# A change to a kernel

A Trainium2 kernel in raw Bass. Each change is traced through the code before it is run; then its result is given, and at the end why.

## The inputs

From the reference program:

~~~python
D_MODEL = 2048
BATCH = 1
SEQ = 256
DEPTH = 2
N_DIFF_HEADS = 4
DIFF_HEAD_DIM = 128
DIFF_V_DIM = 2 * DIFF_HEAD_DIM
N_DIFF_MAPS = 2 * N_DIFF_HEADS
Q_BLOCK = 128
N_RET_HEADS = 4
RET_KEY_DIM = 256
RET_V_DIM = 256
RET_CHUNK = 128
ROPE_BASE = 10000.0
NUM_BUCKETS = 32
MAX_DISTANCE = 128
POOL_WINDOWS = (2, 4, 8, 16)
N_POOL_GROUPS = 4
POOL_GROUP_DIM = D_MODEL // N_POOL_GROUPS
D_FF = 5632
CONV_WIDTH = 3
EPS = 1e-6
NEG_INF = -1e30
DIFF_QK_WIDTH = N_DIFF_HEADS * 2 * DIFF_HEAD_DIM
DIFF_V_WIDTH = N_DIFF_HEADS * DIFF_V_DIM
RET_QK_WIDTH = N_RET_HEADS * RET_KEY_DIM
RET_V_WIDTH = N_RET_HEADS * RET_V_DIM
IN_SPLITS = (DIFF_QK_WIDTH, DIFF_QK_WIDTH, DIFF_V_WIDTH,
             RET_QK_WIDTH, RET_QK_WIDTH, RET_V_WIDTH, RET_V_WIDTH)
IN_WIDTH = sum(IN_SPLITS)
MIX_WIDTH = DIFF_V_WIDTH + RET_V_WIDTH
N_PAR_LAYERS = (DEPTH + 1) // 2
N_POOL_LAYERS = DEPTH // 2
kernel_name = "hybrid_diffattn_retention_pool_convffn"
_drawn_inputs = setup_inputs
def setup_inputs(seed: int = 0) -> dict:
    key = jax.random.key(seed)
    ks = jax.random.split(key, 20)
    f32 = jnp.float32
    nrm = lambda k, shape, s: jax.random.normal(k, shape, f32) * s
    return {
        "x": nrm(ks[0], (BATCH, SEQ, D_MODEL), 1.0),
        "rel_bias": nrm(ks[1], (NUM_BUCKETS, N_DIFF_MAPS), 0.5),
        "mix_norm": 1.0 + nrm(ks[2], (DEPTH, D_MODEL), 0.02),
        "ffn_norm": 1.0 + nrm(ks[3], (DEPTH, D_MODEL), 0.02),
        "final_norm": 1.0 + nrm(ks[4], (D_MODEL,), 0.02),
        "w_in": nrm(ks[5], (N_PAR_LAYERS, D_MODEL, IN_WIDTH), D_MODEL ** -0.5),
        "w_out": nrm(ks[6], (N_PAR_LAYERS, MIX_WIDTH, D_MODEL), MIX_WIDTH ** -0.5),
        "lam_q1": nrm(ks[7], (N_PAR_LAYERS, DIFF_HEAD_DIM), 0.1),
        "lam_k1": nrm(ks[8], (N_PAR_LAYERS, DIFF_HEAD_DIM), 0.1),
        "lam_q2": nrm(ks[9], (N_PAR_LAYERS, DIFF_HEAD_DIM), 0.1),
        "lam_k2": nrm(ks[10], (N_PAR_LAYERS, DIFF_HEAD_DIM), 0.1),
        "diff_subln": 1.0 + nrm(ks[11], (N_PAR_LAYERS, DIFF_V_DIM), 0.02),
        "pool_w": nrm(ks[12], (N_POOL_LAYERS, N_POOL_GROUPS, POOL_GROUP_DIM, POOL_GROUP_DIM), POOL_GROUP_DIM ** -0.5),
        "pool_scale": 1.0 + nrm(ks[13], (N_POOL_LAYERS, D_MODEL), 0.02),
        "w_up": nrm(ks[14], (DEPTH, D_MODEL, 2 * D_FF), D_MODEL ** -0.5),
        "conv_w": nrm(ks[15], (DEPTH, CONV_WIDTH, 2 * D_FF), CONV_WIDTH ** -0.5),
        "conv_b": nrm(ks[16], (DEPTH, 2 * D_FF), 0.01),
        "w_down": nrm(ks[17], (DEPTH, D_FF, D_MODEL), D_FF ** -0.5),
    }
def setup_inputs(seed=0):
    import zlib
    import numpy as np
    out = dict(_drawn_inputs(seed))
    spreads = {}
    factors = {'ffn_norm': 3.319,
     'final_norm': 2.865,
     'lam_k1': 3.146,
     'lam_q2': 3.07,
     'diff_subln': 5.341,
     'pool_scale': 4.934,
     'conv_b': 6.905}
    for name, (base, spread) in spreads.items():
        noise = np.random.default_rng([zlib.crc32(name.encode()), seed]).standard_normal(out[name].shape)
        drawn = base * np.exp(spread * noise) if base else spread * noise
        out[name] = __import__('jax').numpy.asarray(drawn.astype(out[name].dtype))
    for name, factor in factors.items():
        out[name] = (out[name] * factor).astype(out[name].dtype)
    return out
~~~

## The kernel

This version passes the check below. Parts that the changes do not touch are left out, as marked.

~~~python
import math
from contextlib import ExitStack
import concourse.bass as bass
from concourse import mybir
ALU = mybir.AluOpType
ACT = mybir.ActivationFunctionType
AX = mybir.AxisListType
F32 = mybir.dt.float32
F32R = mybir.dt.float32r
P = 128
EPS = 1e-6
LAM_INIT = 0.8 - 0.6 * math.exp(-0.3 * 0)
POOL_WINDOWS = (2, 4, 8, 16)
RAW_SLOTS = 4
KT = 4
def trunk_kernel(nc, xT, rel_bias, norm_g, w_in, w_out, lam, subln, pool_w, pool_scale,
                 w_up, conv, w_down, bucket_onehot, rot_cos, rot_sin, decay, pool_matrix, ident_in, flip_in, outT):
    D, S = xT.shape
# ... lines 19 to 22 left out
    COLS = KT * P
    PAIRS = FF // COLS
    DN_UNITS = FF // COLS
    DN_GROUPS = D // COLS
    UP_UNITS = D // COLS
    BD = rel_bias.shape[1]
    NB = rel_bias.shape[0]
# ... lines 30 to 36 stand in the diff
    HALF = COLS // 2
    ACCS = [(G, 2 * half, 4 * G + 2 * half, 2) for G, (_, kind) in enumerate(GROUPS) if kind == "f" for half in range(2)]
    ACCS += [(G, 0, 4 * G, 4) for G, (_, kind) in enumerate(GROUPS) if kind != "f"]
# ... lines 40 to 46 stand in the diff
    U_UP = [U_OUT + 16, 0]
    U_DN = [U_UP[0] + 8 * PAIRS, 0]
    U_POOL = U_DN[0] + DN_UNITS * DN_GROUPS
    U_UP[1] = U_POOL + 4
    U_DN[1] = U_UP[1] + 8 * PAIRS
    G_OUT = ACC_OUT[-1]
    G_UP = [G_OUT + 4, 0]
    G_DN = [G_UP[0] + 2 * PAIRS, 0]
# ... lines 55 to 65 left out
    H_BASE = [0, DT, 2 * DT, 3 * DT]
    NORM_COLS = [slice(0, S + 2), slice(0, S), slice(S, S + 2), slice(0, S), slice(0, S)]
    SQ_GROUPS = [4, 4, 3, 4, 3]
    SQ_ADDS = [5, 5, 7, 5, 4]
    SQ_BASE = [sum(SQ_ADDS[:n]) for n in range(6)]
# ... lines 71 to 76 stand in the diff
    NEAR = [P + w for w in POOL_WINDOWS]
    ctx = ExitStack()
    with ctx:
        mixer = ExitStack()
        def sb(name, shape, dt=F32, stack=ctx):
            return stack.enter_context(nc.sbuf_tensor(name, shape, dt))
# ... lines 83 to 85 left out
        hi = sb("hi", [P, KT, COLS], F32R)
        lo = sb("lo", [P, KT, COLS], F32R)
# ... lines 88 to 99 left out
        with mixer:
            qb = [sb(f"q{i}", [P, 4, S], stack=mixer) for i in range(2)]
# ... lines 102 to 104 left out
            heads = sb("heads", [P, 8, S], stack=mixer)
            mixed = sb("mixed", [P, DT, 2 * S], F32R, stack=mixer)
            ssq = sb("ssq", [P, 4, S], stack=mixer)
# ... lines 108 to 116 left out
            onehot = sb("onehot", [NB + 1, SPAN], stack=mixer)
# ... lines 118 to 136 left out
        yv = sb("yv", [P, 4, S])
        yg = sb("yg", [P, 4, S])
        z_of = [t.rearrange("p (t k) s -> p t (k s)", t=2) for t in (yv, yg, u, yv)]
        ps = ctx.enter_context(nc.psum_tensor("ps", [P, 8, 512], F32))
        def sem(name):
            return ctx.enter_context(nc.semaphore(name))
# ... lines 143 to 146 left out
        c_in = sem("c_in")
# ... lines 148 to 151 left out
        w_used = sem("w_used")
        evacuated = sem("evacuated")
# ... lines 154 to 161 left out
        rstd_ready = sem("rstd_ready")
# ... lines 163 to 190 left out
        head_rms = sem("head_rms")
        head_rstd = sem("head_rstd")
# ... lines 193 to 199 left out
        m_first = sem("m_first")
        m_in = [sem(f"m_in{i}") for i in range(4)]
        x_turned = sem("x_turned")
        half_in = sem("half_in")
        rows_turned = sem("rows_turned")
# ... lines 205 to 210 stand in the diff
        y0 = sem("y0")
        y1 = sem("y1")
        y2 = sem("y2")
        silu_done = sem("silu_done")
# ... lines 215 to 225 left out
        token_rstd = sem("token_rstd")
        rstd_mm = sem("rstd_mm")
        rstd_copied = sem("rstd_copied")
        out_ready = sem("out_ready")
# ... lines 230 to 235 stand in the diff
        quads_m = qb[1][:, :, :].rearrange("p q e -> p (q e)")
        rstd_b = rstd[:, 0:S]
        rstd_2 = rstd_b.unsqueeze(1).to_broadcast([P, 2, S])
        rstd_4 = rstd_b.unsqueeze(1).to_broadcast([P, 4, S])
        def acc_banks(i):
            return ps[:, 2 * (i % 2):2 * (i % 2) + 2, :]
        def by_block(view):
            return view.rearrange("p t (b s) -> p t b s", b=2)
        def mirrored(view):
            return by_block(view)[:, :, :, ::-1]
        def acc_out(i):
            G, t, _, _ = ACCS[i]
            return gate[:, 4 * (G - 12) + t:4 * (G - 12) + t + 2, :]
        def wide_bank(G):
            return 4 - 4 * (G % 2)
# ... lines 251 to 256 left out
        def _(sp):
            def unit(view, k0, cols, u, slot, first):
                if first is not None:
                    sp.wait_ge(lo_done, first)
                sp.dma_start(raw[:, slot], view[:, k0:k0 + KT, cols]).then_inc(raw_full[slot], 16)
# ... lines 262 to 265 left out
            def move_quads(n):
                for k, G in enumerate(QUAD_GROUPS):
                    if n == 4 * G + 8:
                        sp.wait_ge(rows_turned, k + 1)
                        for b in range(4):
                            for q in range(4):
                                sp.dma_start(quads_u[q * TURN:(q + 1) * TURN, b * S:(b + 1) * S],
                                             turned_u[b * TURN:(b + 1) * TURN, q * S:(q + 1) * S]).then_inc(quad_there[b], 16)
            win = tiles(w_in[0])
            for n in range(U_OUT):
                c, kind = GROUPS[n // 4]
                move_quads(n)
                if kind == "f":
                    c += HALF * (n % 4 // 2)
                    sp.wait_ge(lo_done, KT * (n - 3))
# ... lines 281 to 286 stand in the diff
                if n < 2:
                    for kt in range(KT):
                        t = 4 * n + kt
                        if t:
                            sp.dma_start(x[:, t], tiles(xT)[:, t]).then_inc(x_piece(n, kt), 16)
                        sp.dma_start(raw[:, n, kt], win[:, t, c:c + COLS]).then_inc(w_piece(n, kt), 16)
                        if not t:
                            sp.dma_start(x[:, t], tiles(xT)[:, t]).then_inc(x_piece(n, kt), 16)
                    continue
                if n < 4:
                    sp.dma_start(x[:, 4 * n:4 * n + 4], tiles(xT)[:, 4 * n:4 * n + 4]).then_inc(x_in[n], 16)
                unit(win, 4 * (n % 4), slice(c, c + COLS), n, n % 4, KT * (n - 3) if n >= 4 else None)
                if n == 4:
                    for dst, src in CONSTS:
                        sp.dma_start(dst, src).then_inc(c_in, 16)
            wout = tiles(w_out[0])
            for n in range(16):
                g = n // 4
                if n in (8, 12):
                    sp.wait_ge(m_turned, n // 4 - 1)
                    for b in range(4):
                        for q in range(4):
                            sp.dma_start(quads_m[q * TURN:(q + 1) * TURN, b * S:(b + 1) * S],
                                         turned_m[b * TURN:(b + 1) * TURN, q * S:(q + 1) * S]).then_inc(m_in[b], 16)
                move_quads(U_OUT + n)
                unit(wout, 4 * (n % 4), slice(g * COLS, (g + 1) * COLS), U_OUT + n, n % 4, KT * (U_OUT + n - 3))
            for l in range(DEPTH):
                if l == 1:
                    for g in range(4):
                        unit(tiles(pool_w[0, g]), 0, slice(0, COLS), U_POOL + g, g, free_at(U_POOL, g))
# ... lines 317 to 323 left out
                sp.wait_ge(evacuated, G_UP[l] + 1)
                for b in range(4):
                    for q in range(4):
                        sp.dma_start(quads_v[q * TURN:(q + 1) * TURN, b * S:(b + 1) * S],
                                     turned_v[b * TURN:(b + 1) * TURN, q * S:(q + 1) * S]).then_inc(v_there[b], 16)
# ... lines 329 to 335 left out
            sp.wait_ge(out_ready, 1)
            sp.dma_start(out_k[:, 4:6], x[:, 4:6]).then_inc(out_done, 16)
            sp.wait_ge(out_ready, 3)
            sp.dma_start(out_k[:, 8:12], x[:, 8:12]).then_inc(out_done, 16)
            sp.wait_ge(out_pool, 1)
            sp.dma_start(out_k[:, 0:4], x[:, 0:4]).then_inc(out_done, 16)
            sp.wait_ge(out_ready, 5)
            sp.dma_start(out_k[:, 14:16], x[:, 14:16]).then_inc(out_done, 16)
            sp.wait_ge(out_done, 16 * 6)
        @block.tensor
        def _(pe):
            def wide_unit(n, base, bank, first, last, moving, ready=None, in_rows=None):
                for kt in range(KT):
# ... lines 349 to 358 left out
                    if in_rows is None or kt in in_rows:
                        for row in (0, 2):
# ... lines 361 to 363 left out
                            mm = narrow(row + 1)
                    else:
                        for m in range(4):
                            wide(m)
                            mm = narrow(m)
# ... lines 369 to 371 left out
            def last_unit(n, bank, spare_bank):
                def moving(kt):
                    return act[:, KT * (DN_UNITS - 1) + kt, :]
                def wide(kt, m):
                    pe.matmul(ps[:, bank + m, :], hi[:, kt, m * P:(m + 1) * P], moving(kt), start=False, stop=False,
                              skip_group_check=True)
# ... lines 378 to 380 left out
                def folded(kt):
# ... lines 382 to 384 left out
                    return pe.matmul(out, lo[:, kt, c], moving(kt)[:, 0:S], start=False, stop=kt == KT - 1,
                                     skip_group_check=True)
# ... lines 387 to 393 left out
                pe.wait_ge(evacuated, G_DN[1] + 3)
# ... lines 395 to 403 left out
                for kt in range(1, KT):
                    mm = folded(kt)
                mm.then_inc(tail_mm, 1)
            def final_mean(bank):
                pe.wait_ge(sq_folded, 1)
                for i in range(4):
                    if i:
                        pe.wait_ge(sq_ready, 4 * 4 + 4 + i)
                    part = sqt[:, i, :] if i else sqacc[:, 0, :]
                    for t in range(2):
                        mm = pe.matmul(ps[:, bank, t:t + 1], part[:, t * P:(t + 1) * P], ones[:, 0:1],
                                       start=i == 0 and t == 0, stop=i == 3, skip_group_check=True)
                mm.then_inc(mean_mm, 1)
                pe.wait_ge(token_rstd, 1)
                for copy in range(2):
                    for t in range(2):
                        mm = pe.matmul(ps[:, bank + 1 + copy, t * P:(t + 1) * P], rms[:, 2 + t:3 + t].to_broadcast([P, P]),
                                       ident[:, :], start=t == 0, stop=True, skip_group_check=True)
                    mm.then_inc(rstd_mm, 1)
            def half_unit(n, acc, first, last, j):
                for kt in range(KT):
                    pe.wait_ge(lo_done, KT * n + kt + 1)
                    for a in range(2):
                        mv = h[:, 8 * j + 2 * kt + a, :]
                        for m in range(2):
                            c = slice(a * HALF + m * P, a * HALF + (m + 1) * P)
                            pe.matmul(acc[:, m, :], hi[:, kt, c], mv, start=first and kt == 0 and a == 0, stop=False,
                                      skip_group_check=True)
                        for m in range(2):
                            c = slice(a * HALF + m * P, a * HALF + (m + 1) * P)
# ... lines 434 to 455 stand in the diff
                    pe.wait_ge(lo_done, base + KT * n + kt + 1)
                    if ready is not None:
                        ready(kt)
                    for t in range(2):
                        xh = src[:, KT * j + kt, t * P:(t + 1) * P]
                        xl = src[:, KT * j + kt, S + t * P:S + (t + 1) * P]
                        pe.matmul(acc[:, t, :], xh, hi[:, kt, :], start=first and kt == 0, stop=False,
                                  skip_group_check=True)
                        pe.matmul(acc[:, t, :], xh, lo[:, kt, :], start=False, stop=False, skip_group_check=True)
                        mm = pe.matmul(acc[:, t, :], xl, hi[:, kt, :], start=False, stop=last and kt == KT - 1,
                                       skip_group_check=True)
                    mm.then_inc(w_used, 1)
            def sum_squares(n, bank):
                pe.wait_ge(sq_added, SQ_BASE[n + 1])
                if n != 2:
                    mm = pe.matmul(ps[:, bank, 0:S], ones[:, :], sqacc[:, 0, :], start=True, stop=True,
                                   skip_group_check=True)
                if n in (0, 2):
                    for t in range(2):
                        mm = pe.matmul(ps[:, bank, S + t:S + t + 1], sqacc[:, 0, t * P:(t + 1) * P], ones[:, 0:1],
                                       start=n == 2 and t == 0, stop=True, skip_group_check=True)
                mm.then_inc(norm_sum, 1)
            def scores(a):
                pe.wait_ge(evacuated, 5 * (a // 2) + 4)
# ... lines 480 to 485 left out
                q, k = qb[a // 2], kb[a // 2]
                for m in range(2):
                    t = 2 * (a % 2) + m
                    pe.matmul(ps[:, 4 + m, 0:S], q[:, t, P:2 * P], k[:, t, :], start=True, stop=True,
                              skip_group_check=True)
                    mm = pe.matmul(ps[:, 4 + m, S:S + P], q[:, t, 0:P], k[:, t, 0:P], start=False, stop=True,
                                   skip_group_check=True)
                mm.then_inc(score_mm, 1)
            def turn(a):
# ... lines 495 to 497 left out
                for c in range(3):
                    mm = pe.matmul(ps[:, 6, c * P:(c + 1) * P], am[:, c * P:(c + 1) * P], flip[:, :], start=c == 0,
                                   stop=True, skip_group_check=True)
                mm.then_inc(turned, 1)
            def attend(a):
                pe.wait_ge(turned_sb, a + 1)
                pe.wait_ge(evacuated, 5 * (a // 2) + 5)
# ... lines 505 to 507 left out
                for t in range(2):
                    c = slice((a % 2) * HEAD_V + t * P, (a % 2) * HEAD_V + (t + 1) * P)
                    o = ps[:, 7, t * S:(t + 1) * S]
                    pe.matmul(o[:, 0:P], v[:, 0, c], amT[:, 2 * P:3 * P], start=t == 0, stop=True,
                              skip_group_check=True)
                    pe.matmul(o[:, P:2 * P], v[:, 0, c], amT[:, 0:P], start=False, stop=False, skip_group_check=True)
                    mm = pe.matmul(o[:, P:2 * P], v[:, 1, c], amT[:, P:2 * P], start=False, stop=True,
                                   skip_group_check=True)
                mm.then_inc(head_mm, 1)
            def head_squares(n):
# ... lines 518 to 522 left out
                pe.matmul(ps[:, 6, 0:S], ones[:, :], sqo[:, 0, :], start=True, stop=True,
                          skip_group_check=True).then_inc(ssq_mm, 1)
            def ret_scores(r):
# ... lines 526 to 530 left out
                q, k = qb[r // 2], kb[r // 2]
                for t in range(2):
                    i = 2 * (r % 2) + t
                    pe.matmul(ps[:, 4, 0:S], k[:, i, 0:P], q[:, i, :], start=t == 0, stop=t == 1,
                              skip_group_check=True)
                    mm = pe.matmul(ps[:, 4, S:S + P], k[:, i, P:2 * P], q[:, i, P:2 * P], start=False, stop=t == 1,
                                   skip_group_check=True)
                mm.then_inc(rscore_mm, 1)
            def retain(r):
                pe.wait_ge(decayed, 2 * (r + 1))
                pe.wait_ge(evacuated, 10 + 5 * (r // 2) + 5)
                pe.wait_ge(head_kept, 2 * (4 + r))
                v = vb[r // 2]
                for t in range(2):
                    c = slice((r % 2) * HEAD_V + t * P, (r % 2) * HEAD_V + (t + 1) * P)
                    o = ps[:, 7, t * S:(t + 1) * S]
                    pe.matmul(o, v[:, 0, c], sc[:, 0, 0:S], start=t == 0, stop=False, skip_group_check=True)
                    mm = pe.matmul(o[:, P:2 * P], v[:, 1, c], sc[:, 0, S:S + P], start=False, stop=True,
                                   skip_group_check=True)
                mm.then_inc(head_mm, 1)
# ... lines 551 to 554 left out
                pe.wait_ge(lam_prod, 1)
                pe.matmul(ps[:, 5, 0:2], ones[:, :], lamp[:, 0:2], start=True, stop=True).then_inc(lam_sum, 1)
            for n in range(U_OUT):
                G, j = divmod(n, 4)
                if n in ACC_AT:
# ... lines 560 to 573 stand in the diff
                for a, at in enumerate(ATTN_START):
                    if n == at:
                        scores(a)
                    if n == at + 2:
                        turn(a)
                    if n == at + 3:
                        attend(a)
                    if n == at + 4:
                        head_squares(a)
                for r, at in enumerate(RET_START):
                    if n == at:
                        ret_scores(r)
                    if n == at + 1:
                        retain(r)
                    if n == at + 2:
                        head_squares(4 + r)
            for g in range(4):
                G = G_OUT + g
                pe.wait_ge(evacuated, G - 1)
# ... lines 593 to 595 left out
                for j in range(4):
                    def mixed_tile(kt, j=j):
                        pe.wait_ge(mix_lo, (KT * j + kt) // 2 + 1)
                    if g < 2:
                        token_unit(U_OUT + 4 * g + j, ps[:, wide_bank(G):wide_bank(G) + 2, :], j == 0, j == 3, j,
                                   mixed_tile if g == 0 else None, mixed)
                    else:
                        wide_unit(U_OUT + 4 * g + j, 0, wide_bank(G), j == 0, j == 3, lambda kt: mixed[:, KT * j + kt, :],
                                  None, opening(j))
            for l in range(DEPTH):
                if l == 1:
                    def pool_tokens(g):
# ... lines 608 to 611 left out
                        for m in range(4):
                            c = slice(m * P, (m + 1) * P)
                            out = ps[:, b + m // 2, (m % 2) * S:(m % 2 + 1) * S]
                            pe.matmul(out[:, 0:NEAR[g]], z[:, 0, c], pool_m[:, g, 0:NEAR[g]], start=m % 2 == 0, stop=False,
                                      skip_group_check=True)
                            mm = pe.matmul(out[:, P:2 * P], z[:, 1, c], pool_m[:, g, S:S + P], start=False, stop=True,
                                           skip_group_check=True)
                        mm.then_inc(pooled_mm, 1)
                    for g in range(4):
                        if g == 0:
                            pe.wait_ge(evacuated, G_POOL - 1)
                        if g == 2:
                            pe.wait_ge(evacuated, G_POOL)
# ... lines 625 to 634 left out
                def up(i, first):
                    for gt in range(2):
                        G = G_UP[l] + gt
# ... lines 638 to 651 left out
                for g in range(DN_GROUPS):
                    G = G_DN[l] + g
# ... lines 654 to 665 left out
        def _(sc_e):
            a_ = nc.scalar
# ... lines 668 to 693 left out
            def square(n, g):
# ... lines 695 to 698 left out
                dst = sqt if g else sqacc
                a_.activation(dst[:, :, :], x[:, 4 * g:4 * g + 4, :], ACT.Square).then_inc(sq_ready, 1)
            def root(n, bank):
                sc_e.wait_ge(norm_sum, n + 1)
                w = NORM_COLS[n]
                a_.activation(rms[:, w], ps[:, bank, w], ACT.Sqrt, scale=1.0 / D, bias=eps[:, :]).then_inc(rms_done, 1)
# ... lines 705 to 711 left out
            def keep_turned(a):
# ... lines 713 to 715 left out
                a_.activation(amT[:, :], ps[:, 6, 0:384], ACT.Copy).then_inc(turned_sb, 1)
            def keep_head(n):
# ... lines 718 to 721 left out
                a_.activation(heads[:, 2 * i:2 * i + 2, :], ps[:, 7, :].rearrange("p (t s) -> p t s", t=2),
                              ACT.Copy).then_inc(head_kept, 1)
# ... lines 724 to 727 left out
            def head_root(lo_h, hi_h):
                sc_e.wait_ge(ssq_kept, hi_h)
                c = slice(lo_h % 4, lo_h % 4 + hi_h - lo_h)
                a_.activation(ssq[:, c, :], ssq[:, c, :], ACT.Sqrt, scale=1.0 / HEAD_V, bias=eps[:, :]).then_inc(head_rms, 1)
            def first_half_in(i):
                _, _, n, units = ACCS[i]
                sc_e.wait_ge(w_used, KT * (n + units))
                a_.activation(acc_out(i), acc_banks(i)[:, :, 0:S], ACT.Copy).then_inc(half_in, 1)
            def ret_gate(g):
                sc_e.wait_ge(evacuated, G_OUT - 1 + g)
                a_.activation(gate[:, 4 * g:4 * g + 4, :], gate[:, 4 * g:4 * g + 4, :], ACT.Silu).then_inc(gated_r, 1)
            def mixed_hi(n):
                sc_e.wait_ge(mix_f32, 2 * (n + 1))
                a_.activation(mixed[:, 2 * n:2 * n + 2, 0:S], mt[:, :, :], ACT.Copy).then_inc(mix_hi, 1)
            sc_e.dma_start(gains[:, :, :], norm_g).then_inc(g_in, 16)
            sc_e.wait_ge(setup, 2)
            a_.activation(spare[:, :], eps[:, :], ACT.Copy)
            for n in range(2):
                for kt in range(KT):
# ... lines 747 to 750 left out
                    if n:
                        sc_e.wait_ge(w_used, kt + 1)
                    a_.activation(hi[:, kt, :], raw[:, n, kt, :], ACT.Copy).then_inc(hi_done, 1)
# ... lines 754 to 756 left out
                        h_one(n, kt, 0)
            for n in range(2, 4):
                sc_e.wait_ge(x_in[n], 16)
                h_one(n, 0, 0)
# ... lines 761 to 766 stand in the diff
                        square(0, 1)
                    if n == 6:
                        square(0, 3)
                    if n in (8, 33, 54):
                        a_.activation(spare[:, :], eps[:, :], ACT.Exp if n == 8 else ACT.Sqrt if n == 33 else ACT.Silu)
                    if n == 9:
                        sc_e.wait_ge(lam_sum, 1)
                        a_.activation(lamp[:, 2:4], ps[:, 5, 0:2], ACT.Exp).then_inc(lam_exp, 1)
                    for a, at in enumerate(ATTN_START):
                        if n == at + 2:
# ... lines 777 to 793 stand in the diff
                if n - 1 in ACC_END and GROUPS[(n - 1) // 4][1] == "f":
                    first_half_in(ACC_END[n - 1])
                if n == 7:
                    root(0, 7)
                    sc_e.wait_ge(strip_mm, 1)
                    a_.activation(strip, ps[0:BD, 4, 0:SPAN], ACT.Copy).then_inc(strip_sb, 1)
# ... lines 800 to 805 left out
                for a, at in enumerate(ATTN_START):
                    if n == at + 3:
                        keep_turned(a)
                    if n == at + 4:
                        keep_head(a)
                for r, at in enumerate(RET_START):
                    if n == at + 2:
# ... lines 813 to 819 left out
            def beside_out(n):
                def between(kt):
                    if n == 1 and kt == 1:
                        ret_gate(1)
                    if n == 1 and kt == 2:
                        mixed_hi(5)
# ... lines 826 to 849 left out
            def rows_away(Gv):
                sc_e.wait_ge(evacuated, Gv + 1)
# ... lines 852 to 1007 left out
        def _(ve):
# ... lines 1009 to 1035 left out
            def h_lo_group(n, g, gain, ms=range(4)):
                for m in ms:
                    t = 4 * g + m
                    ve.wait_ge(h_hi, H_BASE[n] + t + 1)
                    ve.scalar_tensor_tensor(h[:, t, S:2 * S], x[:, t, :], gains[:, gain, t:t + 1],
                                            h[:, t, 0:S].bitcast(F32), ALU.mult, ALU.subtract).then_inc(h_lo, 1)
            def invert(n, kt=None):
# ... lines 1043 to 1045 left out
                else:
                    if kt == 0:
                        ve.wait_ge(rms_done, n + 1)
                    w = slice(kt * (S // 4), (kt + 1) * (S // 4) + (w.stop - S if kt == 3 else 0))
                ins = ve.reciprocal(rstd[:, w], rms[:, w])
                if kt is None or kt == 3:
                    ins.then_inc(rstd_ready, 1)
            def take_out(i):
                G, t, n, units = ACCS[i]
                acc = acc_banks(i)
                kind = GROUPS[G][1]
                if kind == "t":
                    ve.wait_ge(w_used, KT * (n + units))
                    for t in range(2):
                        last = ve.tensor_scalar(vb[G // 3 % 2][:, t, :], acc[:, t, :], rstd[:, S + t:S + t + 1], None, ALU.mult)
                    last.then_inc(evacuated, 1)
                    return
                if G >= 12:
                    ve.wait_ge(biased, 8)
                dst = acc_out(i)
                halves = sum(GROUPS[a[0]][1] == "f" for a in ACCS[:i + 1])
                ve.wait_ge(half_in, halves)
# ... lines 1068 to 1095 stand in the diff
                    ve.wait_ge(bias_in, 16)
                else:
                    ve.wait_ge(map2, 2 * a)
                ve.scalar_tensor_tensor(sc[:, :, 0:S], ps[:, 4:6, 0:S], QK_SCALE, bias[:, 2 * a:2 * a + 2, :],
                                        ALU.mult, ALU.add).then_inc(biased, 1)
                ve.scalar_tensor_tensor(sc[:, :, S:S + P], ps[:, 4:6, S:S + P], QK_SCALE, bias[:, 2 * a:2 * a + 2, P:2 * P],
                                        ALU.mult, ALU.add).then_inc(biased, 1)
# ... lines 1103 to 1106 left out
                ve.tensor_scalar(negmx[:, :], mx[:, :], -1.0, None, ALU.mult).then_inc(negmaxed, 1)
            def softmax_back(a):
                ve.wait_ge(exped, 4 * a + 4)
                ve.reciprocal(rden[:, :], den[:, :]).then_inc(inverted, 1)
# ... lines 1111 to 1113 left out
                ve.tensor_scalar(rden[:, 1:4:2], rden[:, 1:4:2], lamv[:, 0:1], None, ALU.mult).then_inc(inverted, 1)
# ... lines 1115 to 1117 left out
                for b, cols in enumerate((slice(0, S), slice(S, S + P))):
                    ve.tensor_scalar(am[:, cols], sc[:, 0, cols], rden[:, 2 * b:2 * b + 1], None, ALU.mult).then_inc(map1, 1)
                ve.wait_ge(map1, 2 * a + 2)
                for b, cols in enumerate((slice(0, S), slice(S, S + P))):
                    ve.scalar_tensor_tensor(am[:, cols], sc[:, 1, cols], rden[:, 2 * b + 1:2 * b + 2], am[:, cols],
                                            ALU.mult, ALU.add).then_inc(map2, 1)
            def fold_head(n):
                ve.wait_ge(head_kept, 2 * (n + 1))
                ve.tensor_tensor(sqo[:, 0, :], sqo[:, 0, :], sqo[:, 1, :], ALU.add).then_inc(sqo_folded, 1)
            def keep_ssq(n):
                ve.wait_ge(ssq_mm, n + 1)
# ... lines 1129 to 1139 stand in the diff
                    ve.wait_ge(setup, 4)
# ... lines 1141 to 1156 stand in the diff
            def mix_ret(n):
                i = n - 4
                ve.wait_ge(ret_normed, i + 1)
                ve.wait_ge(mix_lo, n)
                ve.wait_ge(gated_r, i // 2 + 1)
                ve.tensor_tensor(mt[:, :, :], heads[:, 2 * i:2 * i + 2, :], gate[:, 2 * i:2 * i + 2, :],
                                 ALU.mult).then_inc(mix_f32, 2)
            def mixed_lo(n):
                ve.wait_ge(mix_hi, n + 1)
                ve.wait_ge(mix_f32, 2 * (n + 1))
                ve.tensor_tensor(mixed[:, 2 * n:2 * n + 2, S:2 * S], mt[:, :, :], mixed[:, 2 * n:2 * n + 2, 0:S].bitcast(F32),
                                 ALU.subtract).then_inc(mix_lo, 1)
            def decay_scores(r):
# ... lines 1170 to 1174 left out
                ve.tensor_tensor(sc[:, 0, 0:S], ps[:, 4, 0:S], dec[:, r, :], ALU.mult).then_inc(decayed, 1)
                ve.tensor_tensor(sc[:, 0, S:S + P], ps[:, 4, S:S + P], dec[:, r, 0:P], ALU.mult).then_inc(decayed, 1)
            def turn_mixed(g):
                ve.wait_ge(w_used, KT * (U_OUT + 4 * (g + 1)))
                b = wide_bank(G_OUT + g)
                rows = ps[:, b:b + 2, :].rearrange("p t (m q f) -> p q (t m) f", m=4, q=4)
                ve.transpose(turned_m.rearrange("p (q k s) -> p q k s", q=4, k=8), rows).then_inc(m_turned, 1)
            def add_turned_mixed(g, t):
                for q in range(4):
                    ve.wait_ge(m_in[q], 64 * (g + 1))
                quads = quads_m.rearrange("p (b t m s) -> p t m b s", b=4, t=2, m=4)[:, t]
                xs = x[:, 4 * g:4 * g + 4, t * P:(t + 1) * P].rearrange("p m (b s) -> p m b s", b=4)
                ve.tensor_tensor(xs, quads, xs, ALU.add).then_inc(evacuated if t else m_first, 1)
            def add_mixed(g):
                ve.wait_ge(w_used, KT * (U_OUT + 4 * (g + 1)))
# ... lines 1190 to 1192 left out
                ve.tensor_tensor(xs, ps[:, b:b + 4, S:2 * S], xs, ALU.add).then_inc(evacuated, 1)
# ... lines 1194 to 1200 left out
            def beside_lo(n):
                def between(kt):
                    if n == 5 and kt == 2:
                        add_squares(0, 1)
                    if n == 6 and kt == 0:
                        add_squares(0, 2)
                    if n == 6 and kt == 2:
# ... lines 1208 to 1226 stand in the diff
                    ve.wait_ge(c_in, 16 * N_CONST)
                    ve.tensor_tensor(lamp[:, 0:2], lamv[:, 0:2], lamv[:, 2:4], ALU.mult).then_inc(lam_prod, 1)
                    ve.tensor_scalar(sub[:, :], sub[:, :], 1.0 - LAM_INIT, None, ALU.mult).then_inc(setup, 1)
                if n == 46:
                    scale_quads(10)
                if n - 1 in ACC_END and n > 4:
                    if (n - 1) // 4 in QUAD_GROUPS:
# ... lines 1234 to 1241 left out
                for a, at in enumerate(ATTN_START):
                    if n == at + 1:
                        softmax_front(a)
                    if n == at + 2:
                        softmax_back(a)
                    if n == at + 4:
                        fold_head(a)
                    if n == at + 5:
                        keep_ssq(a)
                for r, at in enumerate(RET_START):
                    if n == at + 1:
                        decay_scores(r)
                    if n == at + 2:
# ... lines 1255 to 1266 stand in the diff
                        h_lo_group(1, n // 4 - 2 if n < 14 else 2, 1, [kt])
                    if n in (7, 11) and kt < 2:
                        add_turned_mixed(n // 4 - 1, kt)
                    if n == 13 and kt == 1:
                        add_squares(1, 1)
                    if n == 0 and kt in (0, 1):
                        invert_part(7, kt)
                    if n == 0 and kt == 2:
                        norm_ret(7)
                    if n == 0 and kt == 3:
                        mix_ret(4)
                    if n == 1 and kt == 0:
                        mixed_lo(4)
                    if n == 1 and kt == 1:
                        mix_ret(5)
                    if n == 1 and kt == 3:
                        mixed_lo(5)
                    if n == 2 and kt == 0:
                        mix_ret(6)
                    if n == 2 and kt == 2:
                        mixed_lo(6)
                    if n == 2 and kt == 3:
                        mix_ret(7)
                    if n == 3 and kt == 0:
                        mixed_lo(7)
                return between
            for n in range(16):
# ... lines 1294 to 1297 left out
                if n == 0:
                    take_out(len(ACCS) - 1)
# ... lines 1300 to 1303 left out
            def turn_first(l):
                ve.wait_ge(w_used, KT * (U_UP[l] + 4))
# ... lines 1306 to 1308 left out
                rows = ps[:, b:b + 2, :].rearrange("p t (m q f) -> p q (t m) f", m=4, q=4)
                ve.transpose(turned_v.rearrange("p (q k s) -> p q k s", q=4, k=8), rows).then_inc(evacuated, 1)
            def scale_first_up(l, t):
                if t == 0:
                    for b in range(4):
                        ve.wait_ge(v_there[b], 64 * (l + 1))
                    ve.wait_ge(rstd_ready, 2 * l + 2)
                quads = quads_v.rearrange("p (b t m s) -> p t m b s", b=4, t=2, m=4)[:, t]
# ... lines 1317 to 1321 left out
            def turn_up(unit_end, Gp):
                ve.wait_ge(w_used, unit_end)
                b = wide_bank(Gp)
                rows = ps[:, b:b + 2, :].rearrange("p t (m q f) -> p q (t m) f", m=4, q=4)
                ve.transpose(turned_u.rearrange("p (q k s) -> p q k s", q=4, k=8), rows).then_inc(evacuated, 1)
            def scale_turned(q, past):
# ... lines 1328 to 1330 left out
                for t in range(2):
                    quads = quads_u.rearrange("p (b t m s) -> p t m b s", b=4, t=2, m=4)[:, t]
# ... lines 1333 to 1358 left out
            def turn_down(l, g, step):
                ve.wait_ge(w_used, KT * (U_DN[l] + DN_UNITS * (g + 1)))
                b, tok, feat = wide_bank(G_DN[l] + g), step // 4 * TURN, step % 4 * TURN
                rows = ps[tok:tok + TURN, b:b + 2, :].rearrange("p t (m f) -> p t m f", m=4)[:, :, :, feat:feat + TURN]
# ... lines 1363 to 1374 left out
            for l in range(DEPTH):
                if l == 1:
                    def pool_out(g):
                        ve.wait_ge(pooled_mm, g + 1)
                        b = POOL_BANKS[g]
                        for m in range(4):
                            t = 4 * g + m
                            last = ve.scalar_tensor_tensor(x[:, t, :], ps[:, b + m // 2, (m % 2) * S:(m % 2 + 1) * S],
# ... lines 1383 to 1545 left out
    onehot = np.zeros((nb + 1, span), np.float32)
# ... lines 1547 to 1570 left out
    S = a["x"].shape[1]
# ... lines 1572 to 1607 left out
~~~

## The check

Each version is built for the chip and then run in the instruction-level simulator with its race detector on. The run must end, and the outputs must be finite and agree with the reference within bounds. A version can fail by a data race, a semaphore race, a deadlock, NaN or inf, wrong values, a read of memory that it has not written, or a refusal by the build. The simulator fills memory that was never written with NaN and refuses most reads of bytes that still belong to an earlier tile.

## Change 1, to the kernel above

~~~diff
--- before.py
+++ after.py
@@ -30,7 +30,7 @@
     SPAN = bucket_onehot.shape[1]
     QK_SCALE = float(P) ** -0.5
     HEAD_V = 256
-    GROUPS = [(0, "n"), (1024, "q"), (2048, "t"), (512, "q"), (1536, "q"), (2560, "t"),
+    GROUPS = [(0, "s"), (1024, "q"), (2048, "t"), (512, "q"), (1536, "q"), (2560, "t"),
               (3072, "q"), (4096, "q"), (5120, "t"), (3584, "q"), (4608, "q"), (5632, "t"),
               (6144, "q"), (6656, "f")]
     NG_IN = len(GROUPS)
@@ -40,7 +40,7 @@
     ACCS.sort()
     ACC_AT = {a[2]: i for i, a in enumerate(ACCS)}
     ACC_END = {a[2] + a[3] - 1: i for i, a in enumerate(ACCS)}
-    ACC_OUT = [sum(2 if GROUPS[a[0]][1] in "nq" else 1 for a in ACCS[:i + 1]) for i in range(len(ACCS))]
+    ACC_OUT = [sum(2 if GROUPS[a[0]][1] in "sq" else 1 for a in ACCS[:i + 1]) for i in range(len(ACCS))]
     QUAD_GROUPS = [G for G, (_, kind) in enumerate(GROUPS) if kind == "q"]
     U_IN = 0
     U_OUT = U_IN + NG_IN * 4
@@ -71,6 +71,9 @@
     POOL_BANKS = [4, 6, 0, 2]
     ATTN_START = (12, 15, 24, 27)
     RET_START = (39, 42, 47, 49)
+    HEAD_INVERT = (4 * 34 + 2, 4 * 36 + 0, 4 * 37 + 2, 4 * 38 + 3, 4 * 47 + 0, 4 * 49 + 0, 4 * 54 + 0)
+    HEAD_MIX = (4 * 35 + 0, 4 * 36 + 3, 4 * 38 + 0, 4 * 39 + 1)
+    RET_NORM = (4 * 47 + 2, 4 * 49 + 2, 4 * 54 + 2)
     bounce = nc.dram_tensor("turned_rows", (P, 4 * S), F32, kind="Internal").ap()
     scratch = nc.dram_tensor("bias_strip", (BD, SPAN), F32, kind="Internal").ap()
     TURN = 32
@@ -205,6 +208,8 @@
         quad_there = [sem(f"quad_there{i}") for i in range(4)]
         half_sum = sem("half_sum")
         u_ready = sem("u_ready")
+        first_turned = sem("first_turned")
+        first_there = [sem(f"first_there{i}") for i in range(4)]
         v_there = [sem(f"v_there{i}") for i in range(4)]
         rows_out = sem("rows_out")
         quad_in = [sem(f"quad_in{i}") for i in range(4)]
@@ -230,6 +235,8 @@
         out_done = sem("out_done")
         turned_u = sqt[:, :, :].rearrange("p q e -> p (q e)")
         quads_u = sqacc[:, :, :].rearrange("p q e -> p (q e)")
+        turned_f = heads[:, 0:4, :].rearrange("p q e -> p (q e)")
+        quads_f = heads[:, 4:8, :].rearrange("p q e -> p (q e)")
         turned_v = yv[:, :, :].rearrange("p q e -> p (q e)")
         quads_v = yg[:, :, :].rearrange("p q e -> p (q e)")
         turned_m = qb[0][:, :, :].rearrange("p q e -> p (q e)")
@@ -281,6 +288,12 @@
                     sp.dma_start(raw[:, n % 4].rearrange("p k (a c) -> p (k a) c", a=2),
                                  win[:, 8 * (n % 2):8 * (n % 2) + 8, c:c + HALF]).then_inc(raw_full[n % 4], 16)
                     continue
+                if n == 8:
+                    sp.wait_ge(first_turned, 1)
+                    for b in range(4):
+                        for q in range(4):
+                            sp.dma_start(quads_f[q * TURN:(q + 1) * TURN, b * S:(b + 1) * S],
+                                         turned_f[b * TURN:(b + 1) * TURN, q * S:(q + 1) * S]).then_inc(first_there[b], 16)
                 if n == 9:
                     for dst, src in TABLES:
                         sp.dma_start(dst, src).then_inc(table_in, 16)
@@ -434,22 +447,19 @@
                             mm = pe.matmul(acc[:, m, S:2 * S], lo[:, kt, c], mv[:, 0:S], start=False,
                                            stop=last and kt == KT - 1 and a == 1, skip_group_check=True)
                     mm.then_inc(w_used, 1)
-            def narrow_unit(n, acc, first, last):
+            def first_unit(n, acc):
                 for kt in range(KT):
                     t = KT * n + kt
-                    xh, xl = h[:, t, 0:S], h[:, t, S:2 * S]
                     pe.wait_ge(lo_done, t + 1)
                     pe.wait_ge(h_hi, t + 1)
-                    for m in range(4):
-                        c, out = slice(m * P, (m + 1) * P), acc[:, m // 2, (m % 2) * S:(m % 2 + 1) * S]
-                        pe.matmul(out, hi[:, kt, c], xh, start=first and kt == 0 and m % 2 == 0, stop=False,
-                                  skip_group_check=True)
-                        pe.matmul(out, lo[:, kt, c], xh, start=False, stop=False, skip_group_check=True)
+                    for b in range(2):
+                        xh = h[:, t, b * P:(b + 1) * P]
+                        pe.matmul(acc[:, b, :], xh, hi[:, kt, :], start=t == 0, stop=False, skip_group_check=True)
+                        pe.matmul(acc[:, b, :], xh, lo[:, kt, :], start=False, stop=False, skip_group_check=True)
                     pe.wait_ge(h_lo, t + 1)
-                    for m in range(4):
-                        c, out = slice(m * P, (m + 1) * P), acc[:, m // 2, (m % 2) * S:(m % 2 + 1) * S]
-                        mm = pe.matmul(out, hi[:, kt, c], xl, start=False, stop=last and kt == KT - 1,
-                                       skip_group_check=True)
+                    for b in range(2):
+                        mm = pe.matmul(acc[:, b, :], h[:, t, S + b * P:S + (b + 1) * P], hi[:, kt, :], start=False,
+                                       stop=n == 3 and kt == KT - 1, skip_group_check=True)
                     mm.then_inc(w_used, 1)
             def token_unit(n, acc, first, last, j, ready=None, src=h, base=0):
                 for kt in range(KT):
@@ -560,14 +570,16 @@
                     i = ACC_AT[n]
                     if i >= 2 and ACCS[i - 2][0] in QUAD_GROUPS:
                         pe.wait_ge(rows_turned, QUAD_GROUPS.index(ACCS[i - 2][0]) + 1)
-                    elif i >= 2:
+                    elif i == 2:
+                        pe.wait_ge(first_turned, 1)
+                    elif i > 2:
                         pe.wait_ge(evacuated, ACC_OUT[i - 2])
                 if GROUPS[G][1] in "tq":
                     token_unit(n, acc_banks(i), j == 0, j == 3, j)
                 elif GROUPS[G][1] == "f":
                     half_unit(n, acc_banks(i), j % 2 == 0, j % 2 == 1, j % 2)
                 else:
-                    narrow_unit(n, acc_banks(i), j == 0, j == 3)
+                    first_unit(n, acc_banks(i))
                 if n == 6:
                     sum_squares(0, 7)
                     strip_and_lambda()
@@ -761,6 +773,9 @@
                 w_hi(n, 0, n, 16, lambda kt: h_one(n, kt + 1, 0) if kt < 3 else None)
             def beside_hi(n):
                 def between(kt):
+                    for i, at in enumerate(HEAD_MIX):
+                        if 4 * n + kt == at + 1:
+                            mixed_hi(i)
                     if kt != 1:
                         return
                     if n == 5:
@@ -777,17 +792,10 @@
                             exps(a)
                     if n == 34:
                         head_root(0, 4)
-                    if n in (35, 37, 39, 41):
-                        mixed_hi((n - 35) // 2)
                 return between
             for n in range(4, U_OUT):
                 w_hi(n, 0, n % 4, 16 * (n // 4 + 1), beside_hi(n))
                 if n == 4:
-                    sc_e.wait_ge(w_used, KT * 4)
-                    for b in range(2):
-                        last = a_.activation(mirrored(qb[0][:, 2 * b:2 * b + 2, :]),
-                                             by_block(acc_banks(0)[:, b, :].rearrange("p (t s) -> p t s", t=2)), ACT.Copy)
-                    last.then_inc(evacuated, 2)
                     square(0, 0)
                 if n == 5:
                     square(0, 2)
@@ -1068,28 +1076,29 @@
                 ve.tensor_tensor(dst, dst, acc[:, :, S:2 * S], ALU.add).then_inc(half_sum, 1)
                 ve.wait_ge(half_sum, halves)
                 ve.tensor_tensor(dst, dst, rstd_2, ALU.mult).then_inc(evacuated, 1)
+            def turn_first_rows():
+                ve.wait_ge(w_used, KT * 4)
+                rows = acc_banks(0).rearrange("p t (m q f) -> p q (t m) f", m=4, q=4)
+                ve.transpose(turned_f.rearrange("p (q k s) -> p q k s", q=4, k=8), rows).then_inc(first_turned, 1)
             def turn_rows(G):
                 ve.wait_ge(w_used, KT * (4 * G + 4))
                 rows = acc_banks(ACC_AT[4 * G]).rearrange("p t (m q f) -> p q (t m) f", m=4, q=4)
                 ve.transpose(turned_u.rearrange("p (q k s) -> p q k s", q=4, k=8), rows).then_inc(rows_turned, 1)
             def scale_quads(G, ts=range(2)):
                 for b in range(4):
-                    ve.wait_ge(quad_there[b], 64 * (QUAD_GROUPS.index(G) + 1))
+                    if G:
+                        ve.wait_ge(quad_there[b], 64 * (QUAD_GROUPS.index(G) + 1))
+                    else:
+                        ve.wait_ge(first_there[b], 64)
                 ve.wait_ge(rstd_ready, 1)
                 if G == 12:
                     ve.wait_ge(biased, 8)
                 dst = gate[:, 0:4, :] if G == 12 else (qb, kb)[G % 3][G // 3 % 2][:, :, :]
                 for t in ts:
-                    quads = quads_u.rearrange("p (b t m s) -> p t m b s", b=4, t=2, m=4)[:, t]
+                    quads = (quads_u if G else quads_f).rearrange("p (b t m s) -> p t m b s", b=4, t=2, m=4)[:, t]
                     r = rstd[:, t * P:(t + 1) * P].rearrange("p (b s) -> p b s", b=4).unsqueeze(1).to_broadcast([P, 4, 4, TURN])
-                    out = mirrored(dst)[:, :, t, :] if G == 3 else dst[:, :, t * P:(t + 1) * P]
+                    out = mirrored(dst)[:, :, t, :] if G in (0, 3) else dst[:, :, t * P:(t + 1) * P]
                     ve.tensor_tensor(out.rearrange("p m (b s) -> p m b s", b=4), quads, r, ALU.mult).then_inc(evacuated, 1)
-            def scale_first():
-                ve.wait_ge(evacuated, 2)
-                ve.wait_ge(rstd_ready, 1)
-                for b in range(2):
-                    q = mirrored(qb[0][:, 2 * b:2 * b + 2, :])
-                    ve.tensor_tensor(q, q, by_block(rstd_2), ALU.mult)
             def softmax_front(a):
                 ve.wait_ge(score_mm, a + 1)
                 if a == 0:
@@ -1129,11 +1138,13 @@
                 if n == 4:
                     ve.wait_ge(mix_f32, 8)
                 ve.tensor_copy(ssq[:, n % 4, :], ps[:, 6, 0:S]).then_inc(ssq_kept, 1)
-            def invert_head(n):
-                ve.wait_ge(head_rms, 1 if n < 4 else 2 if n < 6 else 3)
-                ve.reciprocal(ssq[:, n % 4, :], ssq[:, n % 4, :]).then_inc(head_rstd, 1)
-                ve.wait_ge(head_rstd, n + 1)
+            def invert_part(n, part):
+                if not part:
+                    ve.wait_ge(head_rms, 1 if n < 4 else 2 if n < 6 else 3)
+                c = slice(part * P, (part + 1) * P)
+                ve.reciprocal(ssq[:, n % 4, c], ssq[:, n % 4, c]).then_inc(head_rstd, 1)
             def mix_attn(n):
+                ve.wait_ge(head_rstd, 2 * (n + 1))
                 if n:
                     ve.wait_ge(mix_lo, n)
                 else:
@@ -1141,16 +1152,8 @@
                 for t in range(2):
                     ve.scalar_tensor_tensor(mt[:, t, :], heads[:, 2 * n + t, :], sub[:, t:t + 1], ssq[:, n, :],
                                             ALU.mult, ALU.mult).then_inc(mix_f32, 1)
-            def invert_part(n, part):
-                if not part:
-                    ve.wait_ge(head_rms, 3)
-                c = slice(part * P, (part + 1) * P)
-                ve.reciprocal(ssq[:, n - 4, c], ssq[:, n - 4, c]).then_inc(head_rstd, 1)
             def norm_ret(n):
-                if n < 6:
-                    invert_head(n)
-                else:
-                    ve.wait_ge(head_rstd, 2 * n - 4)
+                ve.wait_ge(head_rstd, 2 * (n + 1))
                 hs = heads[:, 2 * (n - 4):2 * (n - 4) + 2, :]
                 r = ssq[:, n - 4, :].unsqueeze(1).to_broadcast([P, 2, S])
                 ve.tensor_tensor(hs, hs, r, ALU.mult).then_inc(ret_normed, 1)
@@ -1208,19 +1211,26 @@
                         add_squares(0, 3)
                     if n == 8:
                         invert(0, kt)
-                    if n == 9 and kt == 0:
-                        scale_first()
+                    if n == 9 and kt < 2:
+                        scale_quads(0, [kt])
                     if n % 4 == 3 and (n - 7) // 4 in QUAD_GROUPS and n != 47 and kt in (1, 2):
                         scale_quads((n - 7) // 4, [kt - 1])
-                    if n in (34, 36, 38, 40) and kt == 2:
-                        invert_head((n - 34) // 2)
-                    if n == 54 and kt in (0, 1):
-                        invert_part(6, kt)
-                    if n == 54 and kt == 2:
-                        norm_ret(6)
+                    for i, at in enumerate(HEAD_INVERT):
+                        if 0 <= 4 * n + kt - at < 2:
+                            invert_part(i, 4 * n + kt - at)
+                    for i, at in enumerate(HEAD_MIX):
+                        if 4 * n + kt == at:
+                            mix_attn(i)
+                        if 4 * n + kt == at + 2:
+                            mixed_lo(i)
+                    for i, at in enumerate(RET_NORM):
+                        if 4 * n + kt == at:
+                            norm_ret(4 + i)
                 return between
             for n in range(4, U_OUT):
                 w_lo(n, 0, n % 4, between=beside_lo(n))
+                if n == 4:
+                    turn_first_rows()
                 if n == 6:
                     fold_squares(0)
                 if n == 5:
@@ -1255,12 +1265,6 @@
                         fold_head(4 + r)
                     if n == at + 3:
                         keep_ssq(4 + r)
-                if n in (35, 37, 39, 41):
-                    mixed_lo((n - 35) // 2)
-                if n in (34, 36, 38, 40):
-                    mix_attn((n - 34) // 2)
-                if n in (47, 49):
-                    norm_ret(4 + (n - 47) // 2)
             def beside_out(n):
                 def between(kt):
                     if n in (9, 13, 14):
~~~

### Trace

Step 1. The diff in order.
- `GROUPS[0]` changes kind "n" to "s", and `ACC_OUT` counts "sq" as 2.
- Three schedule tuples appear: `HEAD_INVERT`, `HEAD_MIX`, `RET_NORM`.
- New semaphores are `first_turned` and `first_there[0..3]`. New views are `turned_f` = heads[0:4] and `quads_f` = heads[4:8], flattened.
- SP: at n == 8, sixteen quadrant DMAs.
- PE: `first_unit` replaces `narrow_unit` on banks 0-1, and accumulator i == 2 waits `first_turned`.
- ACT: the copy into qb[0] with `evacuated` +2 is removed, and `mixed_hi` moves to `HEAD_MIX` + 1.
- VE: `turn_first_rows` is added, `scale_quads(0)` replaces `scale_first`, and `invert_head` becomes `invert_part` for all heads. mix, mixed_lo and norm move into the kt slots.

Step 2. Group bookkeeping. "s" is not in QUAD_GROUPS, as "n" was not, so QUAD_GROUPS = [1,3,4,6,7,9,10,12] and the `rows_turned` indices hold. ACC_OUT starts 2, 4, 5, 7, 9, 10. In PE dispatch "s" is not in "tq" and is not "f", so it reaches `first_unit`.

Step 3. `first_unit` numbers. n=0, kt=0: t=0, and for b=0 and b=1 the first matmul has start=True, one per bank. Each writes all 512 columns; the zero region is one bank and no other group is open in it. At n=1, kt=2, t=6: start is False and it accumulates. At n=3, kt=3, t=15: stop on both banks. Stationary h[:, t, 128 tokens] with moving hi[:, kt, 512] is one bank of output, the shape `token_unit` uses. The hi part waits `h_hi` t+1 and the low part `h_lo` t+1, before their reads. The three products hi·xh, lo·xh and hi·xl are unchanged. The last matmul still increments `w_used` once, and the Trainium skill (TensorE page) states that matmuls complete in program order, so that increment covers both banks.

Step 4. Is the transpose ordered against PE? `turn_first_rows` waits w_used 16, the end of unit 3. Units 4-7 write banks 2-3, so the read of banks 0-1 meets no collision. Unit 8 is i=2 and returns to banks 0-1 behind `pe.wait_ge(first_turned, 1)`. For i=3, ACCS[1] is group 1, so PE waits rows_turned 1. For i=4 it waits evacuated 5. The two branches cover every reuse.

Step 5. Layout. In `turned_f`, partition b*32+f at (q, t m, s) holds token t*128+b*32+s, feature m*128+q*32+f. The DMA takes rows b*32.. and columns q*256.. to rows q*32.., columns b*256... `quads_f` at partition q*32+f, (b t m s) is therefore feature tile m, as qb expects. S = 256 = 2*4*32 matches. The old path wrote qb[0] mirrored per 128 block; `G in (0, 3)` keeps that reversal. `r` is indexed by the same unreversed token, and the output alone is reversed, so rstd pairs with its token. (qb,kb)[0][0] is qb[0]. Values agree.

Step 6. DMA semaphores. Each `first_there[b]` gets four DMAs of 16, and the wait is for the full 64, so no partial count can satisfy it. SP waits first_turned 1 before reading `turned_f`.

Step 7. Could SP at n=8 close a cycle? It needs VE past lo of unit 4. Raw units 4-7 were issued already, and the unit-8 load itself waits lo_done 20, the same point. VE needs w_used 16, which uses only units 0-3. No cycle.

Step 8. `evacuated` order. All early increments are now on VE: group 0 at n=9 kt 0,1 (values 1,2), group 1 at n=11 (3,4), group 2 after n=11 (5). `scores(0)` waits 4 and so includes both qb[0] halves; `attend(0)` waits 5. `rstd_ready` 1 comes from `invert(0, 3)` at n=8. The ACT block removed took its own `w_used` wait with it; `square(0, 0)` reads x and writes sqacc, not PSUM, so it loses nothing there.

Step 9. Is heads free? `keep_head(0)` first writes heads[0:2] at n=16 after the head_mm chain, which passes `scores`, evacuated 4, and so the completed DMAs and the VE reads of `quads_f`. heads[4:8] are overwritten later still. Among printed lines nothing writes heads earlier. The definition of `strip`, written at n=7, is left out; no overlap can be claimed.

Step 10. Head slots, as 4n+kt. Inverts: 138-139, 144-145, 150-151, 155-156, 188-189, 196-197, 216-217, then head 7 in unit 0 of the out loop. `head_rstd` reaches 2, 4, 6, 8 before mixes at 140, 147, 152, 157, which wait exactly 2(n+1). Norms at 190, 198, 218 need 10, 12, 14; head 7 needs 16 and gets it from its two parts. Every count closes.

Step 11. mt reuse and cross waits. mix 140, ACT hi 141, lo 142. Next 147/148/149, 152/153/154, 157/158/159. Each `mix_attn(n)` waits mix_lo n, already issued. ACT at 141 (n=35, kt 1) waits VE at n=35, kt 0, which needs only the hi of that kt. VE at 142 needs ACT to have passed 141 and produced hi kt 2. For 148, unit 37 kt 0 follows VE at unit 36 kt 3. For 158, unit 39 kt 2 follows unit 39 kt 1. The `mixed_hi` loop stands before `if kt != 1: return`, so kt 0 and kt 2 are reached.

Step 12. ssq reuse. `head_root(0, 4)` at n=34 kt 1 (137) waits ssq_kept 4, last kept at n=32; inverts begin at 138 behind head_rms 1. `keep_ssq(4)` at n=42 waits mix_f32 8, met at 157. norm_ret(4) needs head_rms 2. Its inverse moves from after unit 47 to inside it, at kt 0. The ACT line for head_root(4, 6) is left out. ssq_kept 6 is available after n=45, so ACT can issue it at 46 or 47 without needing VE beyond 47 kt 0; a placement after unit 48 would close a cycle, but the printed lines show none.

Step 13. WAR on heads: `keep_head(4)` at n=41 follows mix_attn(0) at 140 (n=35). Its waits are left out, but mixes 0-3 are all issued by n=39, and heads 5-7 come later still. Five added semaphores and no added memory raise no visible limit. The new transpose is PSUM to SBUF in fp32 on VE, the form of `turn_rows`.

Step 14. Weighing. No printed fault remains. The riskiest new access is the use of heads as staging for group 0; `first_there[b]` at 64, followed by the `evacuated` chain into `scores(0)`, closes it. Residual doubt is the hidden `strip` view and the hidden position of head_root(4, 6). The forecast is a pass.

Verdict before the run: it passes the check (chance of passing: 87 in 100).

### Result

The version passed the check.

## Why change 1 passed

A near version failed with a data race:

~~~text
RaceCondition: Single-core race (core 0)
WRITE(yv) without proper synchronization with prior op WRITE(onehot) that updates c_in to 32, but this WRITE only waited on c_in >= 0. The prior op is SDMA packets on HWDGE queue of SP (qSPDynamicHW) engines 0,1,2,3,4,5,6,7,8,9,10 (#22 on engine 0).
Prior Instruction I-75 :  SP DMACopy out=[dt.float32@onehot_set:[[384, 33], [1, 384]]] in=[dt.float32@in_bucket_onehot_set:[[384, 33], [1, 384]]] queue=qSPDynamicHW mode=Copy oob_is_err=True cce_op=AluOpType.bypass single_packet=False ant_dge_precooked=True  update:S[c_in]+=16
[cut]
~~~

From that version to this one:

~~~diff
--- before.py
+++ after.py
@@ -236,4 +236,6 @@
         turned_u = sqt[:, :, :].rearrange("p q e -> p (q e)")
         quads_u = sqacc[:, :, :].rearrange("p q e -> p (q e)")
+        turned_f = heads[:, 0:4, :].rearrange("p q e -> p (q e)")
+        quads_f = heads[:, 4:8, :].rearrange("p q e -> p (q e)")
         turned_v = yv[:, :, :].rearrange("p q e -> p (q e)")
         quads_v = yg[:, :, :].rearrange("p q e -> p (q e)")
@@ -291,6 +293,6 @@
                     for b in range(4):
                         for q in range(4):
-                            sp.dma_start(quads_v[q * TURN:(q + 1) * TURN, b * S:(b + 1) * S],
-                                         turned_v[b * TURN:(b + 1) * TURN, q * S:(q + 1) * S]).then_inc(first_there[b], 16)
+                            sp.dma_start(quads_f[q * TURN:(q + 1) * TURN, b * S:(b + 1) * S],
+                                         turned_f[b * TURN:(b + 1) * TURN, q * S:(q + 1) * S]).then_inc(first_there[b], 16)
                 if n == 9:
                     for dst, src in TABLES:
@@ -1078,5 +1080,5 @@
                 ve.wait_ge(w_used, KT * 4)
                 rows = acc_banks(0).rearrange("p t (m q f) -> p q (t m) f", m=4, q=4)
-                ve.transpose(turned_v.rearrange("p (q k s) -> p q k s", q=4, k=8), rows).then_inc(first_turned, 1)
+                ve.transpose(turned_f.rearrange("p (q k s) -> p q k s", q=4, k=8), rows).then_inc(first_turned, 1)
             def turn_rows(G):
                 ve.wait_ge(w_used, KT * (4 * G + 4))
@@ -1094,5 +1096,5 @@
                 dst = gate[:, 0:4, :] if G == 12 else (qb, kb)[G % 3][G // 3 % 2][:, :, :]
                 for t in ts:
-                    quads = (quads_u if G else quads_v).rearrange("p (b t m s) -> p t m b s", b=4, t=2, m=4)[:, t]
+                    quads = (quads_u if G else quads_f).rearrange("p (b t m s) -> p t m b s", b=4, t=2, m=4)[:, t]
                     r = rstd[:, t * P:(t + 1) * P].rearrange("p (b s) -> p b s", b=4).unsqueeze(1).to_broadcast([P, 4, 4, TURN])
                     out = mirrored(dst)[:, :, t, :] if G in (0, 3) else dst[:, :, t * P:(t + 1) * P]
~~~

The fragile point is where group 0 is staged at n = 4. `turned_f` and `quads_f` are views of `heads`, which is allocated with `stack=mixer`, in the same scope as `onehot` and `qb`. Tensors of one open scope have separate bytes. `yv` and `yg` are allocated after the `with mixer` block, so they can take bytes that mixer tensors gave back.

The near version staged in `turned_v` and `quads_v`. Its message reports WRITE(yv) against the SP DMA into `onehot` that brings `c_in` to 32, with only `c_in >= 0` waited for. The printed part of the message, cut after the prior instruction, does not name the writing instruction. It is likely `ve.transpose(turned_v...)`, issued after `w_lo(4, ...)`, because SP issues `CONSTS` at `n == 4`. The shared bytes follow from the scopes and the message; no address is printed. The only edits between the two versions are the two added view definitions and the view names at the places that use them.

In the passing version, PE waits `first_turned` before it reuses banks 0-1. SP waits it before its DMAs, and VE waits 64 on each `first_there[b]`. `scores(0)` waits `evacuated` 4, so the later `keep_head(0)` follows the staging reads. The rule that a DMA's data has landed only at the full count comes from the skill's DMA page; the rule against unordered shared bytes comes from the message.

The trace in hindsight. The forecast was right. Steps 4 to 6, 8 and 9 carry it, yet step 9 asks only who writes `heads` and never compares its scope with that of `yv`, the risk the near version shows.

Step 4 is false in "The two branches cover every reuse": the code has three, `QUAD_GROUPS`, `i == 2` and `i > 2`. Step 11 is false in "Each `mix_attn(n)` waits mix_lo n": the wait stands under `if n:`, so only heads 1 to 3 have it.

Steps 9, 12 and 13 rested partly on left-out lines: the `strip` view, the place of `head_root(4, 6)`, and the waits of `keep_head`. The pass settles these for the simulator only; the chip was not run.

To carry over. When a change borrows a buffer as early staging, check in which allocation scope it stands: a tensor allocated after a closed scope may share bytes with tensors that are still being loaded or used at that moment.
